# A change to a kernel

A Trainium2 kernel in raw Bass for eight cores. Each change is traced through the code before it is run; then its result is given, and at the end why.

## The inputs

From the reference program:

~~~python
D_MODEL = 1024
BATCH = 4
SEQ = 8192
DEPTH = 1
CHUNK = 64
Q_BLOCK = 128
EPS = 1e-6
DA_HEADS = 8
DA_HEAD_DIM = D_MODEL // DA_HEADS // 2
DA_V_DIM = 2 * DA_HEAD_DIM
ROPE_THETA = 500000.0
ROPE_DIM = DA_HEAD_DIM // 4
SG_WIDTH = D_MODEL
SG_GROUPS = 8
SG_GROUP_DIM = SG_WIDTH // SG_GROUPS
SG_WINDOW = 128
MEM_LEN = 256
XA_HEADS = 4
XA_HEAD_DIM = D_MODEL // XA_HEADS
D_FF = 4 * D_MODEL
N_BRANCH = 2
Q_COLS = DA_HEADS * 2 * DA_HEAD_DIM
K_COLS = DA_HEADS * 2 * DA_HEAD_DIM
V_COLS = DA_HEADS * DA_V_DIM
SG_COLS = 2 * SG_WIDTH
GATE_COLS = N_BRANCH * D_MODEL
D_IN = Q_COLS + K_COLS + V_COLS + SG_COLS + GATE_COLS
SPLITS = (Q_COLS, Q_COLS + K_COLS, Q_COLS + K_COLS + V_COLS, Q_COLS + K_COLS + V_COLS + SG_COLS)
kernel_name = "hybrid_diffattn_gmlp_gated_block"
def setup_inputs(seed: int = 0) -> dict:
    key = jax.random.key(seed)
    ks = jax.random.split(key, 32)
    f32 = jnp.float32
    def nrm(k, shape, scale):
        return jax.random.normal(k, shape, f32) * scale
    def gain(k, shape):
        return 1.0 + 0.02 * jax.random.normal(k, shape, f32)
    x = jax.random.normal(ks[0], (BATCH, SEQ, D_MODEL), f32)
    mem = jax.random.normal(ks[1], (BATCH, MEM_LEN, D_MODEL), f32)
    start = jax.random.randint(ks[2], (BATCH, 1), 0, 64, dtype=jnp.int32) * CHUNK
    positions = (start + jnp.arange(SEQ, dtype=jnp.int32)[None, :]).astype(jnp.int32)
    L = DEPTH
    return {
        "x": x,
        "mem": mem,
        "positions": positions,
        "g_mix": gain(ks[3], (L, D_MODEL)),
        "w_in": nrm(ks[4], (L, D_MODEL, D_IN), D_MODEL ** -0.5),
        "lam_q1": nrm(ks[5], (L, DA_HEAD_DIM), 0.1),
        "lam_k1": nrm(ks[6], (L, DA_HEAD_DIM), 0.1),
        "lam_q2": nrm(ks[7], (L, DA_HEAD_DIM), 0.1),
        "lam_k2": nrm(ks[8], (L, DA_HEAD_DIM), 0.1),
        "g_subln": gain(ks[9], (L, DA_V_DIM)),
        "sg_ln_g": gain(ks[10], (L, SG_WIDTH)),
        "sg_ln_b": nrm(ks[11], (L, SG_WIDTH), 0.02),
        "sg_w": nrm(ks[12], (L, SG_GROUPS, SG_WINDOW, SG_WINDOW), SG_WINDOW ** -0.5),
        "sg_b": 1.0 + nrm(ks[13], (L, SG_GROUPS, SG_WINDOW), 0.01),
        "w_branch_attn": nrm(ks[14], (L, V_COLS, D_MODEL), V_COLS ** -0.5),
        "w_branch_sg": nrm(ks[15], (L, SG_WIDTH, D_MODEL), SG_WIDTH ** -0.5),
        "w_out": nrm(ks[16], (L, D_MODEL, D_MODEL), D_MODEL ** -0.5),
        "g_xa": gain(ks[17], (L, D_MODEL)),
        "g_mem": gain(ks[18], (L, D_MODEL)),
        "w_xq": nrm(ks[19], (L, D_MODEL, D_MODEL), D_MODEL ** -0.5),
        "w_xkv": nrm(ks[20], (L, D_MODEL, 2 * D_MODEL), D_MODEL ** -0.5),
        "w_xo": nrm(ks[21], (L, D_MODEL, D_MODEL), D_MODEL ** -0.5),
        "g_ffn": gain(ks[22], (L, D_MODEL)),
        "w_ff1": nrm(ks[23], (L, D_MODEL, D_FF), D_MODEL ** -0.5),
        "w_ff2": nrm(ks[24], (L, D_FF, D_MODEL), D_FF ** -0.5),
        "g_final": gain(ks[25], (D_MODEL,)),
    }
~~~

## The kernel

This version passes the check below. Parts that the changes do not touch are left out, as marked.

~~~python
import math
from contextlib import ExitStack
import numpy as np
import ml_dtypes
import concourse.bass as bass
import concourse.mybir as mybir
from concourse.bass_utils import run_bass_kernel_spmd
F32 = mybir.dt.float32
BF = mybir.dt.bfloat16
I32 = mybir.dt.int32
AF = mybir.ActivationFunctionType
ALU = mybir.AluOpType
AX = mybir.AxisListType
D = 1024
S = 8192
NB = 64
NOWN = 32
NG = 8
# ... lines 19 to 32 left out
class Op:
    __slots__ = ("eng", "dma", "reads", "writes", "emit", "deps", "signal",
                 "tokval", "sem", "idx", "waits", "n_dma")
    def __init__(self, eng, dma, reads, writes, emit, sem=None, n_dma=1):
        self.eng = eng
        self.dma = dma
# ... lines 39 to 53 left out
class Prog:
# ... lines 55 to 58 left out
    def mark(self, name):
        if name not in self.marks:
            self.marks[name] = len(self.ops)
    def op(self, eng, emit, reads=(), writes=(), dma=False, sem=None, n_dma=1):
# ... lines 63 to 69 left out
        o = Op(eng, dma, reads, writes, emit, sem, n_dma)
# ... lines 71 to 73 left out
    def analyze(self):
# ... lines 75 to 95 left out
        for o in self.ops:
            per = {}
            for p in o.deps:
                if p.dma:
                    key = ("dma", p.sem)
                else:
                    key = p.eng
# ... lines 103 to 107 left out
            keep = {}
            lw = last_wait[o.eng]
# ... lines 110 to 117 left out
        for o in self.ops:
            if o.dma:
                key = ("dma", o.sem)
# ... lines 121 to 135 left out
                run[("dma", o.sem)] = o.tokval
        self.final = dict(cnt)
    def emit(self, nc):
# ... lines 139 to 141 left out
                keys.add(("dma", o.sem))
            elif o.signal:
                keys.add(o.eng)
        with ExitStack() as es:
# ... lines 146 to 154 left out
            def make(engname):
                myops = [o for o in self.ops if o.eng == engname]
                def body(e):
                    for o in myops:
                        for key, val in o.waits:
                            e.wait_ge(sems[key], val)
# ... lines 161 to 166 left out
                                i_.then_inc(sems[("dma", o.sem)], 16)
# ... lines 168 to 178 left out
def build_program():
# ... lines 180 to 182 left out
        return nc.dram_tensor(name, list(shape), dt, kind="ExternalInput").ap()
    xp = din("xp", [S, D])
    posd = din("posd", [S], I32)
    memd = din("memb", [256, D])
    wall = din("wall", [44, 128, 4096])
# ... lines 188 to 195 left out
    y = nc.dram_tensor("y", [NOWN * 128, D], F32, kind="ExternalOutput").ap()
    def dscr(name, shape, dt=BF):
        return nc.dram_tensor(name, list(shape), dt).ap()
    wb = dscr("wb", [48, 128, 4096])
# ... lines 200 to 203 left out
    Qd = dscr("Qd", [NG, 8, 128, 512])
    aTd = dscr("aTd", [NG, 128, 8, 512])
    nTd = dscr("nTd", [NG, 128, 4, 1024])
    cosD = dscr("cosD", [8, S], F32)
    sinD = dscr("sinD", [8, S], F32)
    with ExitStack() as es:
        def sb(name, shape, dt):
            return es.enter_context(nc.sbuf_tensor(name, list(shape), dt))
# ... lines 212 to 225 left out
        NWP = 4
        wp = [sb(f"wp{i}", [128, 8, 512], BF) for i in range(NWP)]
        b_wp = bufs("wp", NWP)
# ... lines 229 to 237 left out
        G = sb("G", [128, 8192], BF); b_G = bufs("G", 16)
# ... lines 239 to 262 left out
        hidT = gatesT
# ... lines 264 to 274 left out
        ps = es.enter_context(nc.psum_tensor("ps", [128, 8, 512], F32))
        psb = ps.bitcast(BF)
        b_ps = [Buf(f"ps{i}", excl=True) for i in range(8)]
# ... lines 278 to 283 left out
        def stat(name, n):
            c = smn["n"]
            smn["n"] += n
            assert smn["n"] <= 128
# ... lines 288 to 292 left out
        MVt, _ = stat("mv", 8)
# ... lines 294 to 299 left out
        DENt, _ = stat("den", 16)
        b_den = bufs("den", 4)
        RDX, _ = stat("rdx", 16)
        b_rdx = bufs("rdx", 4)
        def dma(eng, out, in_, rd, wr, sem):
            P.op(eng, lambda e: e.dma_start(out=out, in_=in_), reads=rd, writes=wr, dma=True, sem=sem)
        def mm(out, lhsT, rhs, start, stop, rd, wr):
            P.op("pe", lambda e: e.matmul(out, lhsT, rhs, start=start, stop=stop, skip_group_check=True),
                 reads=rd, writes=wr)
        def tr(out, in_, rd, wr):
            P.op("pe", lambda e: e.transpose(out, in_, ident), reads=list(rd) + [b_cb], writes=wr)
        def act(out, in_, func, rd, wr, **kw):
            P.op("act", lambda e: e.activation(out=out, in_=in_, func=func, **kw), reads=rd, writes=wr)
        def tt(out, a, b, op, rd, wr, eng="dve"):
            P.op(eng, lambda e: e.tensor_tensor(out=out, in0=a, in1=b, op=op), reads=rd, writes=wr)
        def ts(out, a, s1, s2, op0, op1, rd, wr):
            if op1 is None:
                P.op("dve", lambda e: e.tensor_scalar(out=out, in0=a, scalar1=s1, scalar2=None, op0=op0),
                     reads=rd, writes=wr)
            else:
                P.op("dve", lambda e: e.tensor_scalar(out=out, in0=a, scalar1=s1, scalar2=s2, op0=op0, op1=op1),
# ... lines 321 to 324 left out
        def copy(out, a, rd, wr, eng="dve"):
            P.op(eng, lambda e: e.tensor_copy(out, a), reads=rd, writes=wr)
        def memset(out, v, wr, rd=(), eng="dve"):
            P.op(eng, lambda e: e.memset(out, v), reads=rd, writes=wr)
        def rsqrt(out, in_, scale, eps, rd, wr):
            act(out, in_, AF.Ln, list(rd) + [b_cf], wr, scale=scale, bias=eps)
            act(out, out, AF.Exp, wr, wr, scale=-0.5)
        cast_bufs = {}
        cast_list = list(range(24, 28)) + list(range(20, 24)) + list(range(6, 14)) + list(range(14, 20))
        for i in range(4):
            cast_list += [28 + 2 * i, 29 + 2 * i, 36 + 2 * i, 37 + 2 * i]
        def emit_cast():
            if cast_list:
                mark = Buf("mark")
# ... lines 339 to 352 stand in the diff
        POST_PANELS = [win(6), win(7), win(8), win(9), win(10), win(11), win(12), win(13)]
        for cg in range(2):
            POST_PANELS += [pan(wb_ba, 0, cg), pan(wb_bs, 0, cg)]
        for wb_ in (wb_out, wM, wVW):
            POST_PANELS += [pan(wb_, 0, 0), pan(wb_, 0, 1)]
        for half in range(2):
            for cgl in range(4):
                cg = half * 4 + cgl
                POST_PANELS.append(pan(wb_ff1, 0, cg))
            for cg in range(2):
                for kgl in range(2):
# ... lines 364 to 373 stand in the diff
                    stage_panel(wst["loaded"])
# ... lines 375 to 398 stand in the diff
                return 4
            bst["n"] += 1
            return (4, 0, 1, 2, 3)[bst["n"] % 5]
        nst = {"nb": 0, "st": 0, "x": 0, "t": 0}
        def nxt(k, n):
            v = nst[k] % n
# ... lines 405 to 407 left out
        now = {"it": 0}
        def later(n, f):
            tasks.append((now["it"] + n, len(tasks), f))
        def run_tasks(upto=None):
            did = False
            while True:
                due = [t for t in tasks if upto is not None or t[0] <= now["it"]]
                if not due:
                    return did
                t = min(due, key=lambda z: z[0])
                tasks.remove(t)
                did = bool(t[2]()) or did
        def force(c):
            while not c["done"]:
                t = min(tasks, key=lambda z: z[0])
                tasks.remove(t)
                t[2]()
        def norm_chain(src, b_src, row, on_act, then=None, final=None):
# ... lines 426 to 441 left out
            def scale():
                dst = nb[n_][:] if final is None else src
                stt(dst, src, RS, vrep[row][:], ALU.mult, ALU.mult, list(b_src) + [b_rs, b_vrep[row]],
                    [b_nb[n_]] if final is None else b_src)
                c["done"] = True
                if then is not None:
                    then()
                if final is not None:
                    final()
            if on_act and flags["tail"]:
                stats()
                root()
                later(1, scale)
            elif on_act:
# ... lines 456 to 458 left out
                later(1, first)
                later(2, scale)
            else:
                stats()
                later(1, root)
                later(2, scale)
            return c
        def bn_block(src, b_src, st, b_st):
            P.op("dve", lambda e: e.bn_stats(st[:, 0:6], src[:, 0:512]), reads=b_src, writes=[b_st])
            P.op("dve", lambda e: e.bn_stats(st[:, 6:12], src[:, 512:1024]), reads=list(b_src) + [b_st], writes=[b_st])
        def transpose8(src, b_src, dst, b_dst, eng="dve"):
            bk = bbank()
            for kc in range(8):
                tr(psb[:, bk, kc * 128:(kc + 1) * 128], src[:, kc * 128:(kc + 1) * 128], b_src, [b_ps[bk]])
            if eng == "dve":
                copy(dst, psb[:, bk, :], [b_ps[bk]], b_dst)
            else:
                act(dst, psb[:, bk, :], AF.Copy, [b_ps[bk]], b_dst)
        def group(lhs, rhs, rd, n=8, out=None):
            bk = bbank()
            o = ps[:, bk, :] if out is None else out(bk)
            for kc in range(n):
                mm(o, lhs(kc), rhs(kc), kc == 0, kc == n - 1, rd(kc), [b_ps[bk]])
            return bk
        def load_x():
# ... lines 484 to 487 left out
            dma("sp", h[:, n % 4, :], xp[n * 128:(n + 1) * 128, :], [], [b_h[n % 4]], f"h{n % 4}")
# ... lines 489 to 493 left out
        def table_load(g):
            if g >= NG:
                return
            for t, d_, b_d, b_t, nm in ((cosT, cosD, b_cosD, b_cos, "cos"), (sinT, sinD, b_sinD, b_sin, "sin")):
                dma("sp", t[:], bass.AP(d_.tensor, g * 1024, [[0, 16], [S, 8], [1, 1024]]), [b_d], [b_t], nm)
        def rope_tile(second, bk, view, dst, b_dst):
            pv_ = ps[:, bk, :].rearrange("p (b t) -> p b t", t=128)
# ... lines 501 to 503 left out
            if not second:
                tt(v3(T[0]), pv_, cv, ALU.mult, [b_ps[bk], b_cos], [b_T[0]])
                tt(v3(T[1]), pv_, sv, ALU.mult, [b_ps[bk], b_sin], [b_T[1]])
            else:
                tt(v3(T[2]), pv_, sv, ALU.mult, [b_ps[bk], b_sin], [b_T[2]])
                tt(v3(T[3]), pv_, cv, ALU.mult, [b_ps[bk], b_cos], [b_T[3]])
# ... lines 510 to 514 left out
        def p1_body(g, nxt_pre):
            def T_(b):
# ... lines 517 to 520 left out
                transpose8(nb[n_], [b_nb[n_]], G[:, b * 1024:(b + 1) * 1024], b_G[2 * b:2 * b + 2])
                if b % 2 == 0:
                    dma("sp", nTd[g, :, b // 2, :], G[:, b * 1024:(b + 1) * 1024], b_G[2 * b:2 * b + 2],
# ... lines 524 to 526 left out
            def proj(b, s):
                return group(lambda kc: nT8[:, b, kc, :], lambda kc: wp[s][:, kc, :],
                             lambda kc: [b_wp[s]] + b_G[2 * b:2 * b + 2])
            def store(kind, half):
                t, b_t = kst[half] if kind == "k" else qst[half]
                for c in range(4):
                    r0 = (half * 4 + c) * 8
                    if kind == "k":
                        o = bass.AP(Kt.tensor, r0 * S + g * 1024, [[64 * S, 16], [S, 8], [1, 1024]])
                        b_o = b_Kt[g][half * 4 + c]
                    else:
                        o = bass.AP(Qd.tensor, g * 8 * 128 * 512 + r0 * 512, [[64 * 512, 16], [512, 8], [1, 512]])
                        b_o = b_Qd[g][half * 4 + c]
                    n = len(b_t) // 4
                    dma("sp", o, t[:, c, :], b_t[n * c:n * (c + 1)], [b_o], f"{kind}st{half}")
            def feature_unit(kind, half, s, c, th):
                if kind == "k":
                    t, b_t = kst[half]
                    b0, bs_ = th * 4, 1
                else:
                    t, b_t = qst[half]
                    b0, bs_ = 0, 2
                bk = group(lambda kc: wp[s][:, kc, c * 128:(c + 1) * 128],
                           lambda kc: nT8[:, b0:b0 + 4 * bs_:bs_, kc, :],
                           lambda kc: [b_wp[s]] + b_G[2 * b0:2 * b0 + 8 * bs_])
# ... lines 552 to 556 left out
                if half == 0 and c < 2:
                    rope_tile(c == 1, bk, lambda z: z[:].rearrange("p (b t) -> p b t", t=128)[:, b0:b0 + 4 * bs_:bs_, :],
                              dst, bd)
                else:
                    copy(dst(c), ps[:, bk, :], [b_ps[bk]], bd(c))
            T_(0)
            yield "item"
# ... lines 564 to 572 stand in the diff
                elif kind == "k":
                    units = [("k", c, th) for th in range(2) for c in range(4)]
                else:
                    units = [("q", c, 0) for c in range(4)]
                for j, (_, u, th) in enumerate(units):
                    if kind == "v":
                        t, b_t = vst[half]
                        bk = proj(u, s)
                        act(t[:, :, u, 0:128], ps[:, bk, :].rearrange("p (h e) -> p h e", e=128), AF.Copy,
                            [b_ps[bk]], b_t)
# ... lines 583 to 595 stand in the diff
                        yield "item"
                    hook(g)
                if kind == "v":
                    t, b_t = vst[half]
                    dma("sp", Vs[half * 4:half * 4 + 4, :, g * 8 * 129:(g + 1) * 8 * 129].rearrange("h p e -> p h e"),
                        t.rearrange("p h b e -> p h (b e)"), b_t, [b_Vs[g][half]], f"vst{half}")
                else:
                    store(kind, half)
            def go():
                flags["p1"] = g + 1
                kv_pump()
            later(9, go)
# ... lines 608 to 625 left out
        def xprep_pre():
# ... lines 627 to 631 left out
            def chains():
                for b in range(2):
                    xpc.append(norm_chain(h[:, b, :], [b_h[b]], 0, False))
            later(9, chains)
        def xprep_body(nxt_pre):
            for b in range(2):
# ... lines 638 to 640 left out
                yield "item"
# ... lines 642 to 644 left out
            for pn in range(4):
                s = take(XP_PANELS[pn])
                for c2 in range(2):
                    bk = bbank()
                    for cc in range(2):
                        ctl = c2 * 2 + cc
                        for kc in range(8):
                            mm(ps[:, bk, cc * 256:(cc + 1) * 256], wp[s][:, kc, ctl * 128:(ctl + 1) * 128],
                               nT[:, 0:2, kc, :], cc == 0 and kc == 0, kc == 7, [b_wp[s]] + b_nT[0:2], [b_ps[bk]])
# ... lines 654 to 659 stand in the diff
            transpose8(SV[:, 0:1024], b_S, WsT[:].rearrange("p g i -> p (g i)"), [b_WsT])
            yield "item"
            Mst = G[:].rearrange("p (k c) -> p k c", c=1024)
            wqT = AX_[:].rearrange("p (c d) -> p c d", d=1024)
            for pn in range(2):
                s = take(XP_PANELS[4 + pn])
                for hl in range(2):
                    hx = pn * 2 + hl
                    for cc in range(2):
                        c4 = hl * 2 + cc
                        bk = bbank()
                        for kc in range(8):
# ... lines 672 to 677 stand in the diff
                        for kk in range(2):
                            kc = k2 * 2 + kk
                            for cc in range(2):
                                c4 = hl * 2 + cc
                                mm(ps[:, bk, kk * 256:(kk + 1) * 256], wqT[:, c4, kc * 128:(kc + 1) * 128],
                                   kx[:, hx * 2 + cc, :], kk == 0 and cc == 0, cc == 1,
                                   b_A[2 * c4:2 * c4 + 2] + b_U, [b_ps[bk]])
                        copy(Mst[:, k2 * 2:k2 * 2 + 2, hx * 256:(hx + 1) * 256],
                             ps[:, bk, :].rearrange("p (k c) -> p k c", c=256), [b_ps[bk]], b_G[4 * k2:4 * k2 + 4])
                        yield "item"
                free_panel()
            for cg in range(2):
                dma("sp", wb[44 + cg].rearrange("p (k c) -> p k c", c=512), Mst[:, :, cg * 512:(cg + 1) * 512], b_G,
                    [b_wM], "wM")
            VWst = h.bitcast(BF)[:, :, :].rearrange("p a b -> p (a b)").rearrange("p (k c) -> p k c", c=1024)
            for pn in range(2):
                s = take(XP_PANELS[6 + pn])
                for hx in range(4):
                    for mb in range(2):
                        bk = bbank()
                        for cc in range(2):
# ... lines 699 to 704 stand in the diff
                dma("sp", wb[46 + cg].rearrange("p (k c) -> p k c", c=512), VWst[:, :, cg * 512:(cg + 1) * 512], b_h,
                    [b_wVW], "wVW")
            flags["xprep"] = True
            pump_panels()
        def post_pre(g):
            dma("sp", nT[:].rearrange("p b k t -> p b (k t)"), nTd[g], [b_nTd[g]], b_nT, "nTl")
        def post_body(g, nxt_pre):
            dma("sp", aT, aTd[g], [b_aTd[g]], b_A, "aTl")
            def feat(s, ctl, src, b_src):
                return group(lambda kc: wp[s][:, kc, ctl * 128:(ctl + 1) * 128], lambda kc: src(kc),
                             lambda kc: [b_wp[s]] + b_src(kc))
# ... lines 716 to 725 left out
            yield "solo"
            for cg in range(2):
                s = take(win(6 + cg))
                for ctl in range(4):
                    ct = cg * 4 + ctl
                    bk = feat(s, ctl, lambda kc: nT[:, :, kc, :], lambda kc: b_nT)
                    act(uT[:, ct, :], ps[:, bk, :], AF.Gelu_apprx_tanh, [b_ps[bk]], [b_U[ct]])
                free_panel()
                yield "item"
            for cg in range(2):
                s = take(win(8 + cg))
                for b in range(4):
                    bk = group(lambda kc: nT[:, b, kc, :], lambda kc: wp[s][:, kc, :], lambda kc: [b_wp[s], b_nT[b]])
                    act(h[:, b, cg * 512:(cg + 1) * 512], ps[:, bk, :], AF.Gelu_apprx_tanh, [b_ps[bk]], [b_h[b]])
# ... lines 740 to 746 left out
                free_panel()
                yield "item"
            for cg in range(4):
                s = take(win(10 + cg))
                for ctl in range(4):
                    ct = cg * 4 + ctl
                    bk = feat(s, ctl, lambda kc: nT[:, :, kc, :], lambda kc: b_nT)
                    act(gatesT[:, ct, :], ps[:, bk, :], AF.Sigmoid, [b_ps[bk]], [b_G[ct]])
# ... lines 755 to 758 left out
                free_panel()
                yield "item"
            yield "endsolo"
            for b in range(4):
                n_ = lnn[b]
                for hf in range(2):
                    bk = bbank()
                    mm(ps[:, bk, :], ones1[:], bs2[:, hf * 512:(hf + 1) * 512], True, False, [b_ones1, b_bs2],
                       [b_ps[bk]])
                    for gl in range(4):
                        gi = hf * 4 + gl
                        mm(ps[:, bk, gl * 128:(gl + 1) * 128], nb[n_][:, gi * 128:(gi + 1) * 128], WsT[:, gi, :],
                           False, gl == 3, [b_nb[n_], b_WsT], [b_ps[bk]])
                    tt(sgoT[:, hf * 4:hf * 4 + 4, b * 128:(b + 1) * 128],
                       ps[:, bk, :].rearrange("p (c t) -> p c t", t=128),
                       uT[:, hf * 4:hf * 4 + 4, b * 128:(b + 1) * 128], ALU.mult,
                       [b_ps[bk]] + b_U[hf * 4:hf * 4 + 4], b_S[hf * 4:hf * 4 + 4])
                    yield "item"
            for b in range(4):
                dma("sp", h[:, b, :], xp[(8 * g + 2 * b) * 128:(8 * g + 2 * b + 1) * 128, :], [], [b_h[b]], f"h{b}")
            for cg in range(2):
                sa = take(pan(wb_ba, 0, cg))
                ss = take(pan(wb_bs, 0, cg))
                for ctl in range(4):
                    ct = cg * 4 + ctl
                    ta_, tb_ = nxt("t", 4), nxt("t", 4)
                    bk = feat(sa, ctl, lambda kc: aT[:, kc, :], lambda kc: [b_A[kc]])
                    tt(T[ta_][:], ps[:, bk, :], gatesT[:, ct, :], ALU.mult, [b_ps[bk], b_G[ct]], [b_T[ta_]])
                    yield "item"
                    bk = feat(ss, ctl, lambda kc: sgoT[:, kc, :], lambda kc: [b_S[kc]])
                    tt(T[tb_][:], ps[:, bk, :], gatesT[:, 8 + ct, :], ALU.mult, [b_ps[bk], b_G[8 + ct]], [b_T[tb_]])
                    tt(mergedT[:, ct, :], T[ta_][:], T[tb_][:], ALU.add, [b_T[ta_], b_T[tb_]], [b_mT[ct]])
                    yield "item"
                free_panel(2)
            def resid(bk, b, cg):
                tt(h[:, b, cg * 512:(cg + 1) * 512], ps[:, bk, :], h[:, b, cg * 512:(cg + 1) * 512], ALU.add,
                   [b_ps[bk], b_h[b]], [b_h[b]])
            def tok_unit(s, b, cg, lhs, rd, row):
                bk = group(lambda kc: lhs(b, kc), lambda kc: wp[s][:, kc, :], lambda kc: [b_wp[s]] + rd(b, kc))
                resid(bk, b, cg)
                if cg == 1:
                    ch[b] = norm_chain(h[:, b, :], [b_h[b]], row, flags["tail"])
# ... lines 801 to 804 left out
            def softmax(b, cg, bk):
                for j in range(2):
                    hx = cg * 2 + j
                    act(Ph[:, b, hx * 256:(hx + 1) * 256], ps[:, bk, j * 256:(j + 1) * 256], AF.Exp, [b_ps[bk]],
                        [b_U[2 * b + cg], b_den[b]], scale=1.0 / 16.0, accum_out=DENt[:, b * 4 + hx:b * 4 + hx + 1])
            def softnorm(b):
                P.op("dve", lambda e: e.reciprocal(RDX[:, b * 4:b * 4 + 4], DENt[:, b * 4:b * 4 + 4]),
                     reads=[b_den[b]], writes=[b_rdx[b]])
                for hx in range(4):
                    ts(Ph[:, b, hx * 256:(hx + 1) * 256], Ph[:, b, hx * 256:(hx + 1) * 256],
                       RDX[:, b * 4 + hx:b * 4 + hx + 1], None, ALU.mult, None,
                       [b_U[2 * b + hx // 2], b_rdx[b]], [b_U[2 * b + hx // 2]])
            def Tp(b):
                transpose8(Ph[:, b, :], b_U[2 * b:2 * b + 2], AX_[:, b * 1024:(b + 1) * 1024], b_A[2 * b:2 * b + 2])
            def score_unit(s, b, cg):
                bk = group(lambda kc: nT[:, b, kc, :], lambda kc: wp[s][:, kc, :], lambda kc: [b_wp[s], b_nT[b]])
                softmax(b, cg, bk)
                if cg == 1:
                    later(1, lambda: softnorm(b))
            def relu_square(bk, dst, b_dst, view):
                t_ = nxt("t", 4)
                act(T[t_][:], ps[:, bk, :], AF.Relu, [b_ps[bk]], [b_T[t_]])
                tt(dst, view(T[t_]), view(T[t_]), ALU.mult, [b_T[t_]], b_dst)
            def blocks(s2, unit, tail_t):
                for b in range(4):
                    for cg in range(2):
                        unit(s2[cg], b, cg)
                        yield "item"
                    t = tail_t.get(b)
                    if t is not None:
                        t()
                        yield "item"
                free_panel(2)
            ch = {}
            s2 = [take(pan(wb_out, 0, cg)) for cg in range(2)]
            for z in blocks(s2, lambda s, b, cg: tok_unit(s, b, cg, lambda b, kc: mergedT[:, kc, b * 128:(b + 1) * 128],
                                                          lambda b, kc: [b_mT[kc]], 1),
                            {1: lambda: Tn(0), 2: lambda: Tn(1), 3: lambda: Tn(2)}):
                yield z
            s2 = [take(pan(wM, 0, cg)) for cg in range(2)]
            for z in blocks(s2, score_unit, {0: lambda: Tn(3), 1: lambda: Tp(0), 2: lambda: Tp(1), 3: lambda: Tp(2)}):
                yield z
            ch = {}
            s2 = [take(pan(wVW, 0, cg)) for cg in range(2)]
            for z in blocks(s2, lambda s, b, cg: tok_unit(s, b, cg, lambda b, kc: PTx[:, b, kc, :],
                                                          lambda b, kc: b_A[2 * b:2 * b + 2], 2),
                            {0: lambda: Tp(3), 1: lambda: Tn(0), 2: lambda: Tn(1), 3: lambda: Tn(2)}):
                yield z
            s = take(pan(wb_ff1, 0, 0))
            for b in range(4):
                if b == 2:
                    Tn(3)
                    yield "item"
                bk = bbank()
                for ctl in range(4):
                    for kc in range(8):
                        mm(ps[:, bk, ctl * 128:(ctl + 1) * 128], wp[s][:, kc, ctl * 128:(ctl + 1) * 128], nT[:, b, kc, :],
                           ctl == 0 and kc == 0, ctl == 3 and kc == 7, [b_wp[s], b_nT[b]], [b_ps[bk]])
                relu_square(bk, hidT[:, 0:4, b * 128:(b + 1) * 128], b_G[0:4],
                            lambda t: t[:].rearrange("p (c t) -> p c t", t=128))
                yield "item"
            free_panel()
            for half in range(2):
                for cgl in range(1 - half, 4):
                    cg = half * 4 + cgl
                    s = take(pan(wb_ff1, 0, cg))
                    for ctl in range(4):
                        ct = cgl * 4 + ctl
                        bk = feat(s, ctl, lambda kc: nT[:, :, kc, :], lambda kc: b_nT)
                        relu_square(bk, hidT[:, ct, :], [b_G[ct]], lambda t: t[:])
                        yield "item"
                    free_panel()
                if half == 1:
                    nxt_pre()
# ... lines 879 to 887 stand in the diff
                            norm_chain(h[:, b, :], [b_h[b]], 3, False, final=lambda r0=r0, b=b: dma(
                                "sp", y[r0:r0 + 128, :], h[:, b, :], [b_h[b]], [b_y], "yout"))
                        yield "item"
                    free_panel(2)
        b_Kt = [bufs(f"Kt{g}_", 8) for g in range(NG)]
        b_Vs = [bufs(f"Vs{g}_", 2) for g in range(NG)]
        b_Qd = [bufs(f"Qd{g}_", 8) for g in range(NG)]
        b_nTd = bufs("nTd", NG)
        b_aTd = bufs("aTd", NG)
# ... lines 897 to 899 left out
        for g in range(NG):
            for hd in range(8):
                for c in [g] + list(range(g)):
                    kvseq.append((g, hd, c))
        kvst = {"loaded": 0, "freed": 0, "qloaded": 0, "qfreed": 0}
        def kv_pump():
            while kvst["loaded"] < len(kvseq) and kvst["loaded"] < kvst["freed"] + NKV:
                g, hd, c = kvseq[kvst["loaded"]]
                if g >= flags["p1"]:
                    return
                if c == g:
# ... lines 911 to 914 left out
                    dma("sp", QTh[n % NQH][:], Qd[g, hd, :, :], b_Qd[g], [b_QTh[n % NQH]], f"qh{n % NQH}")
                s = kvst["loaded"] % NKV
                kvst["loaded"] += 1
                dma("sp", Kc[s][:], Kt[hd * 128:(hd + 1) * 128, c * 1024:(c + 1) * 1024], b_Kt[c],
                    [b_Kc[s]], f"kc{s}")
                dma("sp", Vc[s][:], Vs[hd, :, c * 8 * 129:(c + 1) * 8 * 129], [b_Vs[c][hd // 4]], [b_Vc[s]], f"vc{s}")
        def acc(qi, m):
            n = qi * 2 + m
# ... lines 923 to 929 stand in the diff
            ov = oraw[:].rearrange("p (q m) e -> p q m e", m=2)
            o0 = ov[:, :, 0, 0:128]
            o1 = ov[:, :, 1, 0:128]
            def f1():
                P.op("dve", lambda e: e.reciprocal(RDEN.rearrange("p (a o) -> p a o", o=1), oraw[:, :, 128:129]),
                     reads=b_oraw, writes=[b_rden])
                ts(LRt, RDEN.rearrange("p (q m) -> p m q", m=2)[:, 1, :], LAM, None, ALU.mult, None,
                   [b_rden, b_lams], [b_lr])
            def f2():
                tt(t32[:], o1, bcast(LRt, [[1, 4], [0, 128]]), ALU.mult, b_oraw + [b_lr], [b_t32], eng=eng)
            def f3():
                tt(o32[:], o0, bcast(RDEN, [[2, 4], [0, 128]]), ALU.mult, b_oraw + [b_rden], [b_o32], eng=eng)
            def f4():
                tt(o32[:], o32[:], t32[:], ALU.subtract, [b_o32, b_t32], [b_o32], eng=eng)
            def f5():
                tt(t32[:], o32[:], o32[:], ALU.mult, [b_o32], [b_t32], eng=eng)
# ... lines 946 to 952 left out
                    stt(abf[par][:, q, :], o32[:, q, :], RSA[:, q:q + 1], gsub[:], ALU.mult, ALU.mult,
                        [b_o32, b_rsa, b_gsub], [b_abf[par]])
            def f8():
                bk = bbank()
                for q in range(4):
                    tr(psb[:, bk, q * 128:(q + 1) * 128], abf[par][:, q, :], [b_abf[par]], [b_ps[bk]])
# ... lines 959 to 965 stand in the diff
        done = {"heads": 0}
        mids = []
        def att_stream():
            prev = None
            pi = 0
            npt = 0
            for g in range(NG):
                for hd in range(8):
                    while g >= flags["p1"]:
                        yield "wait"
                    chunks = [g] + list(range(g))
                    ntot = 8 * len(chunks)
                    for ci, c in enumerate(chunks):
                        kv_pump()
                        sl = pi // 4 % NKV
                        assert pi // 4 < kvst["loaded"]
                        qs = (g * 8 + hd) % NQH
                        for pr in range(4):
# ... lines 984 to 986 left out
                            for j in range(2):
                                kl = pr * 2 + j
                                for m in range(2):
                                    mm(ps[:, 2 * j + m, c0:512], Kc[sl][m * 64:(m + 1) * 64, kl * 128:(kl + 1) * 128],
                                       QTh[qs][m * 64:(m + 1) * 64, c0:512], True, True,
                                       [b_Kc[sl], b_QTh[qs]], [b_ps[2 * j + m]])
                            for j in range(2):
# ... lines 994 to 996 left out
                                act(PT[pb][:, :, c0:512], ps[:, 2 * j:2 * j + 2, c0:512], AF.Exp,
                                    [b_ps[2 * j], b_ps[2 * j + 1]], [b_PT[pb]], scale=0.125)
                                if ci == 0:
                                    if j == 0 and g < 3:
                                        memset(PT[pb][64:128, :, c0:c0 + 64], 0.0, [b_PT[pb]], [b_PT[pb]])
                                    else:
                                        mk = bcast(mask[:, 2 if j == 0 else pr % 2, :], [[0, 2], [1, 128]])
                                        tt(PT[pb][:, :, c0:c0 + 128], PT[pb][:, :, c0:c0 + 128], mk, ALU.mult,
                                           [b_PT[pb], b_mask], [b_PT[pb]], eng="dve" if g < 3 else "pool")
                                pair.append((kl, pb))
                            cur = (pair, sl, q0, ci == 0 and pr == 0, ci == len(chunks) - 1 and pr == 3, g, hd,
                                   pr == 3)
                            yield "mid"
                            if prev is not None:
# ... lines 1011 to 1013 left out
                            yield "item"
                    if hd == 7 and g + 1 >= flags["p1"]:
                        pv(prev)
                        prev = None
                        yield "item"
            if prev is not None:
                pv(prev)
                yield "item"
        def pv(it):
            pair, sl, q0, first, last, g, hd, endchunk = it
            for j, (kl, pb) in enumerate(pair):
                for qi in range(q0, 4):
                    for m in range(2):
                        bk, c = acc(qi, m)
                        st_ = first and j == 0 and (qi, m) in ((0, 0), (1, 1), (3, 0))
                        mm(ps[:, bk, c:c + 129], PT[pb][:, m, qi * 128:(qi + 1) * 128],
                           Vc[sl][:, kl * 129:(kl + 1) * 129], st_, last and j == 1,
                           [b_PT[pb], b_Vc[sl]], [b_ps[bk]])
            if endchunk:
                kvst["freed"] += 1
                if last:
                    kvst["qfreed"] += 1
                kv_pump()
            if last:
                finalize(g, hd)
# ... lines 1039 to 1050 stand in the diff
                t, b_t = slots[sl]
                tf = t.bitcast(F32)
                dma("sp", tf, wall[n][:, hf * 2048:(hf + 1) * 2048], [], b_t, f"stg{sl}")
                parts.append((hf, tf, b_t))
            def cast_panel():
                for hf, tf, b_t in parts:
                    copy(wp[s][:, hf * 4:hf * 4 + 4, :].rearrange("p k c -> p (k c)"), tf, b_t, [b_wp[s]])
# ... lines 1058 to 1065 stand in the diff
        dma("sp", vrep[0][:], bass.AP(vecs.tensor, 0, [[0, 128], [1, D]]), [], [b_vrep[0]], "vrc0")
        stage_panel(0)
        load_x()
        posi = T[0].bitcast(I32)
        dma("sp", posi[:], bass.AP(posd.tensor, 0, [[0, 8], [512, 16], [1, 512]]), [], [b_T[0]], "cst2")
        load_x()
        load_x()
# ... lines 1073 to 1104 left out
            tt(lamp[:, 1, :], lq[:, 2, :], lq[:, 3, :], ALU.mult, [b_oraw[0]], [b_oraw[0]])
            P.op("dve", lambda e: e.tensor_reduce(out=lams[:, 0:2], in_=lamp, axis=AX.X, op=ALU.add),
                 reads=[b_oraw[0]], writes=[b_lams])
            act(lams[:, 2:4], lams[:, 0:2], AF.Exp, [b_lams], [b_lams])
            tt(lams[:, 0:1], lams[:, 2:3], lams[:, 3:4], ALU.subtract, [b_lams], [b_lams])
            ts(lams[:, 3:4], lams[:, 0:1], 0.2, None, ALU.add, None, [b_lams], [b_lams])
        def vectors():
# ... lines 1112 to 1119 stand in the diff
        hooks = {1: first_unit, 2: lambda: allow(3), 4: rotary, 7: lambda: table_load(0),
                 10: lambda: unstage(2), 11: lambda: allow(4), 17: lambda: unstage(3), 18: lambda: allow(5),
                 36: lam_prep, 24: lambda: unstage(4), 25: lambda: allow(6), 32: lambda: unstage(5)}
        hst = {"n": 0}
        def allow(n):
            wst["allowed"] = n
            pump_panels()
        def hook(g):
            if g == 0:
                hst["n"] += 1
                f = hooks.pop(hst["n"], None)
                if f is not None:
# ... lines 1132 to 1138 stand in the diff
            kind, g = jobs[i]
            if kind == "p1":
                return lambda: p1_pre(g)
            if kind == "post":
                return lambda: post_pre(g)
            return xprep_pre
        def b_stream():
            for i, (kind, g) in enumerate(jobs):
                if kind == "p1":
                    body = p1_body(g, pre_of(i + 1))
                elif kind == "xp":
                    body = xprep_body(pre_of(i + 1))
                else:
                    while done["heads"] < 8 * (g + 1):
                        yield "wait"
                    body = post_body(g, pre_of(i + 1))
                for z in body:
                    yield z
        A_ = att_stream()
# ... lines 1158 to 1164 stand in the diff
            a_did = False
            if a_live and not solo:
                flags["dense"] = False
                z = next(A_, None)
                if z == "mid":
                    run_mid()
                    z = next(A_, None)
                if z is None:
                    a_live = False
                    flags["tail"] = True
                a_did = z == "item"
            flags["dense"] = solo or not a_did
# ... lines 1177 to 1179 left out
            while b_live:
                z = next(B_, None)
                if z is None:
                    b_live = False
                elif z == "solo":
                    solo = True
                    flags["dense"] = True
# ... lines 1187 to 1191 left out
        assert not tasks and not mids and done["heads"] == 64 and not cast_list and not hooks and not staged
# ... lines 1193 to 1196 left out
def own_blocks(hf):
    out = []
    for i in range(NOWN):
        if i % 2 == 0:
            out.append(2 * i + (0 if hf == 0 else 1))
        else:
            out.append(2 * i + (1 if hf == 0 else 0))
# ... lines 1204 to 1223 left out
def kernel(x, mem, positions, g_mix, w_in, lam_q1, lam_k1, lam_q2, lam_k2, g_subln,
# ... lines 1225 to 1238 left out
    def panels(w):
# ... lines 1240 to 1243 left out
    shared = {
        "wall": np.ascontiguousarray(np.concatenate([panels(w) for w in mats], axis=0)),
# ... lines 1246 to 1250 left out
    for c in range(8):
        b, hf = c // 2, c % 2
        ob = own_blocks(hf)
        owns.append(ob)
# ... lines 1255 to 1259 left out
        m["xp"] = np.ascontiguousarray(x[b][rows])
# ... lines 1261 to 1263 left out
        in_maps.append(m)
    res = run_bass_kernel_spmd(nc, in_maps, core_ids=list(range(8)))
# ... lines 1266 to 1272 left out
~~~

## The check

Each version is built for the chip and then run in the instruction-level simulator with its race detector on. The run must end, and the outputs must be finite and agree with the reference within bounds. A version can fail by a data race, a semaphore race, a deadlock, NaN or inf, wrong values, a read of memory that it has not written, or a refusal by the build. The simulator fills memory that was never written with NaN and refuses most reads of bytes that still belong to an earlier tile. The race detector takes semaphore waits and drains, with what follows from them, as order. Queue order serves between TensorE's matmuls and transposes, except in the row-tile case below; on another engine it does not order a compute instruction's write after an earlier compute instruction's read, whatever the distance. It also counts as data races, when nothing orders them, two engines on one PSUM bank and 32-partition quadrant, reads included; two matmuls from different row tiles of one tiling mode into one bank and quadrant; and two Pool instructions in which different Q7 cores both read or both write the same 16 partitions, the cores being counted from each operand's start partition. A wait on an engine's compute instruction covers its earlier compute instructions. Most reads of SBUF or PSUM bytes last written under another tensor's name are refused, padding included.

## Change 1, to the kernel above

~~~diff
--- before.py
+++ after.py
@@ -339,14 +339,17 @@
                 P.ops[-1].writes.append(mark)
                 n = cast_list.pop(0)
                 cast_bufs[n] = Buf(f"cast{n}")
-                dma("pool", wb[n], wall[n], [mark], [cast_bufs[n]], f"cast{len(cast_list) % 4}")
+                dma("pool", wb[n], wall[n], [mark], [cast_bufs[n]], f"cast{n}")
         b_wM = Buf("wM")
         b_wVW = Buf("wVW")
         def pan(w, kg, cg):
             return w[0] + kg * w[1] + cg
         def win(cg):
             return cg
-        P1_PANELS = [win(4), win(3), win(5), win(2), win(1), win(0)]
+        P1_ORDER = [(4, 3, 5, 2, 1, 0)] + [((4, 3, 1, 0, 5, 2), (5, 2, 1, 0, 4, 3))[g % 2] for g in range(1, NG)]
+        P1_LOADS = list(P1_ORDER[0])
+        for g in range(1, NG):
+            P1_LOADS += P1_ORDER[g][4:]
         XP_PANELS = [pan(wb_xkv, 0, 0), pan(wb_xkv, 0, 1), pan(wb_xkv, 0, 2),
                      pan(wb_xkv, 0, 3), pan(wb_xq, 0, 0), pan(wb_xq, 0, 1),
                      pan(wb_xo, 0, 0), pan(wb_xo, 0, 1)]
@@ -364,10 +367,13 @@
                     kg = half * 2 + kgl
                     POST_PANELS.append(pan(wb_ff2, kg, cg))
         panels = []
-        wst = {"loaded": 0, "taken": 0, "freed": 0, "allowed": 2}
+        wst = {"loaded": 0, "allowed": 2}
         staged = {}
+        free_slots = list(range(NWP))
+        resident = {}
+        taken = []
         def pump_panels():
-            while wst["loaded"] < len(panels) and wst["loaded"] < wst["freed"] + NWP:
+            while wst["loaded"] < len(panels) and free_slots:
                 if wst["loaded"] < 6:
                     if wst["loaded"] >= wst["allowed"]:
                         return
@@ -375,24 +381,25 @@
                     continue
                 n = panels[wst["loaded"]]
                 src_b = {44: b_wM, 45: b_wM, 46: b_wVW, 47: b_wVW}.get(n) or cast_bufs.get(n)
-                if src_b is None or n >= 44 and not flags["xprep"]:
+                if src_b is None or n >= 44 and not flags["xprep"] or n in resident:
                     return
-                s = wst["loaded"] % NWP
+                s = free_slots.pop(0)
+                resident[n] = s
                 wst["loaded"] += 1
                 dma("sp", wp[s][:].rearrange("p k c -> p (k c)"), wb[n], [src_b], [b_wp[s]], f"wp{s}")
         def take(want):
             pump_panels()
-            n = wst["taken"]
-            assert panels[n] == want and n < wst["loaded"]
-            while n in staged:
-                staged.pop(n)()
-            wst["taken"] += 1
-            return n % NWP
+            if want in staged:
+                staged.pop(want)()
+            taken.append(want)
+            return resident[want]
         def free_panel(n=1):
-            wst["freed"] += n
-            assert wst["freed"] <= wst["taken"]
+            for _ in range(n):
+                free_slots.append(resident.pop(taken.pop(0)))
             pump_panels()
-        flags = {"dense": True, "xprep": False, "p1": 0, "tail": False}
+        def keep_panel():
+            taken.pop(0)
+        flags = {"dense": True, "xprep": False, "p1": 0, "tail": False, "hold": False}
         bst = {"n": 0}
         def bbank():
             if not flags["dense"]:
@@ -564,9 +571,11 @@
             T_(1)
             yield "item"
             for pn in range(6):
-                s = take(P1_PANELS[pn])
-                kind = "vkvkqq"[pn]
-                half = (0, 1, 1, 0, 1, 0)[pn]
+                n = P1_ORDER[g][pn]
+                s = take(n)
+                kind = "qqkkvv"[n]
+                half = n % 2
+                keep = g < NG - 1 and (kind == "q" or pn >= (2 if g == 0 else 4))
                 if kind == "v":
                     memset(vst[half][0][:, :, :, 128:129], 1.0, vst[half][1])
                     units = [("v", b, 0) for b in range(8)]
@@ -583,13 +592,16 @@
                     else:
                         feature_unit(kind, half, s, u, th)
                     if j == len(units) - 1:
-                        if g > 0:
+                        if g > 0 and kind != "q":
                             emit_cast()
-                        free_panel()
+                        if keep:
+                            keep_panel()
+                        else:
+                            free_panel()
                         if pn == 3:
                             nxt_pre()
-                    if pn == 5 and j == 1:
-                        table_load(g + 1)
+                    if n == max((0, 2), key=P1_ORDER[g].index) and u == 1 and j >= len(units) - 4:
+                        later(8, lambda: table_load(g + 1))
                     yield "item"
                     if pn == 0 and u + 2 < 8:
                         T_(u + 2)
@@ -654,6 +666,8 @@
                     dst = (kx, vx)[pn // 2]
                     ct = (pn % 2) * 4 + c2 * 2
                     act(dst[:, ct:ct + 2, :], ps[:, bk, :].rearrange("p (c t) -> p c t", t=256), AF.Copy, [b_ps[bk]], b_U)
+                    if c2 == 1:
+                        emit_cast()
                     yield "item"
                 free_panel()
             nxt_pre()
@@ -672,6 +686,8 @@
                             tr(psb[:, bk, kc * 128:(kc + 1) * 128], wp[s][:, kc, c4 * 128:(c4 + 1) * 128],
                                [b_wp[s]], [b_ps[bk]])
                         copy(wqT[:, c4, :], psb[:, bk, :], [b_ps[bk]], b_A[2 * c4:2 * c4 + 2])
+                        if cc == 1:
+                            emit_cast()
                         yield "item"
                     for k2 in range(4):
                         bk = bbank()
@@ -699,6 +715,8 @@
                             mm(ps[:, bk, :], vx[:, hx * 2 + cc, mb * 128:(mb + 1) * 128], wp[s][:, hx * 2 + cc, :],
                                cc == 0, cc == 1, b_U + [b_wp[s]], [b_ps[bk]])
                         act(VWst[:, hx * 2 + mb, pn * 512:(pn + 1) * 512], ps[:, bk, :], AF.Copy, [b_ps[bk]], [b_h[hx]])
+                        if mb == 1 and hx % 2 == 1:
+                            emit_cast()
                         yield "item"
                 free_panel()
             for cg in range(2):
@@ -879,9 +897,14 @@
                 for cg in range(2):
                     s2 = [take(pan(wb_ff2, half * 2 + kgl, cg)) for kgl in range(2)]
                     for b in range(4):
-                        bk = group(lambda kc: hidT[:, kc, b * 128:(b + 1) * 128],
-                                   lambda kc: wp[s2[kc // 8]][:, kc % 8, :],
-                                   lambda kc: [b_wp[s2[kc // 8]], b_G[kc]], n=16)
+                        bk = bbank()
+                        for kc in range(16):
+                            mm(ps[:, bk, :], hidT[:, kc, b * 128:(b + 1) * 128], wp[s2[kc // 8]][:, kc % 8, :], kc == 0,
+                               kc == 15, [b_wp[s2[kc // 8]], b_G[kc]], [b_ps[bk]])
+                            if kc == 7 and g in (NG - 3, NG - 2):
+                                flags["hold"] = True
+                                yield "item"
+                                flags["hold"] = False
                         resid(bk, b, cg)
                         if half == 1 and cg == 1:
                             r0 = (g * 4 + b) * 128
@@ -923,7 +946,8 @@
             return 5 + n // 3, (n % 3) * 129
         def finalize(g, hd):
             par = hd % 2
-            eng = "dve" if g < 3 else "pool"
+            end = g == NG - 1 and hd == 7
+            eng = "dve" if end else "pool"
             copy(oraw[:, 0:3, :].rearrange("p a e -> p (a e)"), ps[:, 5, 0:387], [b_ps[5]], [b_oraw[0]])
             copy(oraw[:, 3:6, :].rearrange("p a e -> p (a e)"), ps[:, 6, 0:387], [b_ps[6]], [b_oraw[1]])
             copy(oraw[:, 6:8, :].rearrange("p a e -> p (a e)"), ps[:, 7, 0:258], [b_ps[7]], [b_oraw[2]])
@@ -959,7 +983,7 @@
                 copy(aTs[par][:], psb[:, bk, 0:512], [b_ps[bk]], [b_aTs[par]])
                 dma("sp", aTd[g, :, hd, :], aTs[par][:], [b_aTs[par]], [b_aTd[g]], f"ats{par}")
                 done["heads"] += 1
-            steps = ((1, 1, 1, 2, 2, 2, 3, 4, 6), (1, 4, 4, 5, 5, 7, 8, 9, 11))[g >= 3]
+            steps = (1, 1, 1, 2, 2, 3, 4, 5, 6) if g < 3 or end else (1, 4, 4, 5, 5, 7, 8, 9, 11)
             for n, f in zip(steps, (f1, f2, f3, f4, f5, f6, f6b, f7)):
                 later(n, f)
             mids.append((now["it"] + steps[-1], f8))
@@ -1039,12 +1063,14 @@
         slots = [(nT[:].rearrange("p b k t -> p (b k t)"), b_nT), (mflat, b_mT), (AX_[:], b_A), (SV2[:, 0:4096], b_S2)]
         order = [0, 1, 2, 3, 0, 1, 0, 1, 0, 1, 0, 1]
         def stage_panel(i):
-            n = P1_PANELS[i]
-            s = wst["loaded"] % NWP
+            n = P1_LOADS[i]
+            s = free_slots.pop(0)
+            resident[n] = s
             wst["loaded"] += 1
-            for j in sorted(staged):
+            for m in list(staged):
+                j = P1_LOADS.index(m)
                 if set(order[2 * i:2 * i + 2]) & set(order[2 * j:2 * j + 2]):
-                    staged.pop(j)()
+                    staged.pop(m)()
             parts = []
             for hf in range(2):
                 sl = order[2 * i + hf]
@@ -1058,8 +1084,9 @@
                 def back():
                     cast_bufs[n] = Buf(f"cast{n}")
                     dma("sp", wb[n], wp[s][:].rearrange("p k c -> p (k c)"), [b_wp[s]], [cast_bufs[n]], f"wst{s}")
-                later(3, back)
-            staged[i] = cast_panel
+                if i < 4:
+                    later(3 if i < 2 else 40, back)
+            staged[n] = cast_panel
         load_x()
         dma("sp", cf[:], cfd, [], [b_cf], "cst0")
         dma("sp", ident_t[:], cbd, [], [b_cb], "cst1")
@@ -1112,8 +1139,7 @@
             for vi, row in ((1, 1), (2, 2), (3, 3), (4, 5), (5, 6)):
                 dma("sp", vrep[vi][:], bass.AP(vecs.tensor, row * D, [[0, 128], [1, D]]), [], [b_vrep[vi]], f"vrc{vi}")
         def unstage(n):
-            if n in staged:
-                staged.pop(n)()
+            staged.pop(P1_LOADS[n], lambda: None)()
         def first_unit():
             unstage(1)
             small()
@@ -1132,7 +1158,10 @@
                     f()
         jobs = [("p1", g) for g in range(NG)] + [("xp", 0)] + [("post", g) for g in range(NG)]
         for kind, g in jobs:
-            panels.extend({"p1": P1_PANELS, "xp": XP_PANELS, "post": POST_PANELS}[kind])
+            if g == 0:
+                panels.extend({"p1": P1_LOADS, "xp": XP_PANELS, "post": []}[kind])
+            if kind == "post":
+                panels.extend(POST_PANELS)
         def pre_of(i):
             if i >= len(jobs):
                 return lambda: None
@@ -1158,7 +1187,7 @@
         B_ = b_stream()
         a_live, b_live, solo = True, True, False
         def run_mid():
-            if mids and mids[0][0] <= now["it"]:
+            if mids and mids[0][0] <= now["it"] and not flags["hold"]:
                 mids.pop(0)[1]()
         while a_live or b_live:
             now["it"] += 1
~~~

### Trace

1. Hunks in order.
- `emit_cast`: one semaphore `cast{n}` per panel instead of four shared.
- `P1_ORDER`, `P1_LOADS`: the panel order per g, and a shorter load list.
- `free_slots`, `resident`, `taken`, `keep_panel`: slots of `wp` by name instead of modulo 4.
- `p1_body`: kind and half from n, panels kept, fewer casts, `table_load` deferred by 8.
- `xprep_body`: three new `emit_cast` sites.
- ff2: a yield inside an accumulation group, with `flags["hold"]`.
- `finalize`: Pool for g < 3, DVE for the last head, new delays.
- `stage_panel`: write-back for i < 4 only, delayed by 40 for i = 2, 3.
- `unstage`, `panels`, `run_mid`: adapted.

2. Semaphore count. `cast_list` has 4+4+8+6+16 = 38 entries, so 38 names replace 4. The printed other names (`wp`, `wst`, `stg`, `h`, `kc`, `vc`, `qh`, `vrc` and the like) run to some dozens. The Trainium skill gives 256 semaphores per core, of which some are reserved, and +34 does not approach that. Each cast semaphore now has one DMA, so no wait can be met by a different cast.

3. Panel decode. `"qqkkvv"[n]`, `n % 2` on (4,3,5,2,1,0) gives v0,k1,v1,k0,q1,q0, the old table. Both later orders start with a v panel (4 or 5). This is needed because `T_(u + 2)` at pn 0 supplies blocks just ahead of `proj(u, s)`. All eight blocks are ready before the first k or q panel.

4. Slots by hand. g=0: loads 4,3,5,2 fill the four slots. 4 is freed at pn 0 and 1 takes its slot; 3 is freed at pn 1 and 0 takes that one. `keep` holds 5,2,1,0. g=1, order (5,2,1,0,4,3): freeing 5 admits load 4, freeing 2 admits load 3; q panels and pn ≥ 4 are kept, leaving 1,0,4,3. g=2, order (4,3,1,0,5,2): 4 and 3 give way to 5 and 2. This alternates to g=7, where `keep` is false and frees admit the XP panels. `P1_LOADS` after the first six is 4,3,5,2,…,4,3, matching. `taken` is first in, first out, and every caller takes one or two and frees or keeps the same number in order. No `resident[want]` misses in this walk.

5. Are panels 0 and 1 ever read back from `wb` though `back` skips i = 4, 5? They are loaded once and kept until g=7, and never occur again in `panels`. No unwritten DRAM read arises there.

6. Does the delayed `back` for 5 and 2 still see its own panel in `wp[s]`? Count iterations with one B item each. T_(0), T_(1) at 1, 2; pn 0 unit u at 3+2u up to u=6 at 15; unit n ≥ 6 at 9+n. Hook 10 runs at 19, so `unstage(2)` schedules panel 5's `back` at 59. The g=0 body ends at 48. g=1 runs T at 49 and 50, unit 0 at 51, unit 7 at 64, where 5 is freed and its slot reloaded: 59 < 64. Panel 2: hook 17 at 26, `back` at 66, freed at 72. `force` can only pull `back` earlier, and it is created after the copies it must follow. The margin is 5 and 6 iterations. The lines after `z = next(B_, None)` are partly left out, so the one-item rate is not fully visible; more than one item per iteration there would break this count, and fewer would widen it.

7. `back` sets `cast_bufs[n]` before the pump needs it: 4 at about 6 and 3 at about 8, well before 64 and 72; 5 and 2 are needed in g=2. The load reads `[src_b]`, so it waits on the write-back's DMA.

8. Staging. Keys are now panel numbers, and `P1_LOADS.index(m)` gives the first occurrence, which is i. Slots at hook 11: 3 is still free and 0 has been returned, so panel 2 gets slot 3. At `allow(5)` slot 0 is free, and at `allow(6)` slot 1 is. The landing areas follow `order` as before.

9. Casts. 4 non-q panels × 7 groups = 28. XP adds 4 (`c2 == 1`), 4 (`cc == 1`) and 4 (`hx` odd, `mb == 1`): 40 ≥ 38, so `not cast_list` holds. The XP panels lie among the first 8 casts. Panels 6–19 are within the first 22. ff1 and ff2 finish in xprep, before any post. Each new site follows an ACT or DVE op, on which the mark is placed.

10. `table_load`. For g=0 it is panel 0 at pn 5, j=1; for odd g, panel 0 at pn 3, j=1; for even g ≥ 2, panel 2 at pn 5, and j ≥ 4 with u=1 gives j=5. In every case both rope units have been emitted, since rope reads the tables only for half 0 and c < 2. Does it come late? The tightest case leaves 2 items, then T twice and 14 items of pn 0 before panel 2's rope: about 18 against 8 iterations. It is emitted in time, and Buf dependencies order the overwrite.

11. The ff2 yield. An accumulation group stays open in `bk` while A emits. For posts 5 and 6 attention is at g ≥ 6 or ended. With A live, every step returns "item" ("wait" needs g ≥ `flags["p1"]`, which is 8 by then), so `dense` is false and `bbank` returns 4. A writes banks 0–3 for scores and 5–7 for `acc`; the Trainium skill says a first matmul clears bits only in its own bank and quadrants. The other `bbank` user, f8, goes through `run_mid`, which `not flags["hold"]` blocks. Tasks f1 to f7 and the `final` DMA take no bank in the printed lines. If A ends during the hold, nothing else enters bank 4 before the group resumes.

12. The hold delays f8 by one iteration at most, since the next yield has hold false. `abf[par]` is rewritten two heads later, over 50 iterations away at g ≥ 6. Post's wait on `done["heads"]` merely yields.

13. `finalize` steps for g=0: heads are 4 iterations apart, with single `oraw`, `t32`, `o32`. Head T: f2, f3 at T+1, f6b at T+4, f7 at T+5. The next head copies `oraw` at T+4, and its f1, f2, f3 fall due at T+5, the same iteration as the old f7. Does f3 overwrite `o32` before f7 reads it? `min` with key `z[0]` takes the earliest inserted among ties, and f7 of the older head was appended first. RSA's next write is f6b at T+8. f8 at T+6 precedes the next same-parity f7 at T+13. The old values survive.

14. Pool operands for g < 3 are SBUF tiles only; PSUM evacuation stays on DVE through `copy`. All operands span all partitions, so cores keep their own 16. The Trainium skill warns of cross-core staleness on Pool; these operands name the same partitions throughout. Pool now also queues casts among these, but each wait points to an earlier emitted op, so no cycle forms. The last head on DVE follows head 6 by 32 iterations, and the shared buffers carry the dependency.

15. Weighing. No step reached a fault. The riskiest new access is the late write-back of panels 5 and 2 from `wp[s]`, closed by `later(3 if i < 2 else 40, back)` against the frees at 64 and 72. Next is the `o32` tie, closed by insertion order. If the count fails, the result would be wrong values. The forecast is a pass.

Verdict before the run: it passes the check (chance of passing: 82 in 100).

### Result

The version passed the check. It also gave the right result on a Trainium2 chip.

## Why change 1 passed

A near version failed with a semaphore race:

~~~text
SemaphoreRace: Pool (I-57982) increments semaphore 103:s_d_cast0 from 128 to 144 and is not ordered after SP (I-60070)'s wait for it >= 128, which can be met by Pool (I-57951) (incremented it to 128) and also by this update: on hardware the wait may pass after either.
~~~

From that version to this one:

~~~diff
--- before.py
+++ after.py
@@ -340,5 +340,5 @@
                 n = cast_list.pop(0)
                 cast_bufs[n] = Buf(f"cast{n}")
-                dma("pool", wb[n], wall[n], [mark], [cast_bufs[n]], f"cast{len(cast_list) % 4}")
+                dma("pool", wb[n], wall[n], [mark], [cast_bufs[n]], f"cast{n}")
         b_wM = Buf("wM")
         b_wVW = Buf("wVW")
~~~

The easiest break is the load that waits for a cast. Under `cast{len(cast_list) % 4}` the 38 casts share four semaphores at 16 counts each. `cast0` is used by casts 2, 6, ..., so its eighth (128) is cast 30 and its ninth (144) is cast 34. By `cast_list` these are panels 39 and 41. With four casts in each of seven groups, 28 go out in `p1_body`; 30 and 34 now go out at the new sites in `xprep_body`.

The message says exactly this: Pool takes `s_d_cast0` from 128 to 144, and nothing orders that after SP's wait for 128. The DMA page of the Trainium skill gives the reason: two DMAs in flight on one semaphore can fill each other's count, so the wait may pass before panel 39 has landed.

`f"cast{n}"` gives each panel its own semaphore, incremented by one DMA, so a wait for 16 has one source. The passing kernel also has the `% 4` line, but casts after every panel of groups 1 to 7, so all 38 leave before xprep. Which wait orders them there is not printed; the early emission likely protected it.

The trace in hindsight. Step 2 decided it: "Each cast semaphore now has one DMA, so no wait can be met by a different cast." It did not say what sharing would have cost; step 15 ranked the write-back of panels 5 and 2 higher. The pass settles the doubt of step 6 about one B item per iteration, as far as the result goes; its rate rested on left-out lines. Step 2's "some dozens" of other semaphores was a guess, and the build accepted the total. Step 11's bank argument, with f6 unprinted, gave no race.

To carry over. When a change moves DMAs that share a semaphore by count, check that the next DMA's increment is ordered after each earlier wait on it or after the increments which that wait counts, or give each DMA in flight its own semaphore.
